# Interleaving the two directions' matmuls in the chunk recurrence `steps`, with a narrower state update, a different start of the output group and a new filler schedule `SL`

A Trainium2 kernel in Tile, reviewed for correctness before it was run.

## The reference

~~~python
import math
import jax, jax.numpy as jnp
from jax import lax
import numpy as np
D_MODEL = 1024
BATCH = 1
SEQ = 1024
DEPTH = 1
CTX_LEN = 256
GRID_W = 64
D_MIX = D_MODEL
D_CONV = D_MIX // 2
D_RWKV = D_MIX - D_CONV
RWKV_HEAD = 64
RWKV_HEADS = D_RWKV // RWKV_HEAD
W_LORA = 64
A_LORA = 64
G_LORA = 128
N_DIR = 2
D_FF = ((8 * D_MODEL // 3 + 127) // 128) * 128
PROJ = 3 * D_CONV + 3 * D_RWKV + W_LORA + A_LORA + G_LORA
RMS_EPS = 1e-6
GN_EPS = 64e-5
DECAY_SCALE = math.exp(-0.5)
kernel_name = "hybrid_conv_rwkv7_convffn_dit"
def rms_norm(x, g):
    xf = x.astype(jnp.float32)
    y = xf * lax.rsqrt(jnp.mean(xf * xf, axis=-1, keepdims=True) + RMS_EPS)
    return (y * g.astype(jnp.float32)).astype(x.dtype)
def modulate(h, shift, scale):
    return h * (1 + scale) + shift
def split_proj(p):
    sizes = (D_CONV, D_CONV, D_CONV, D_RWKV, D_RWKV, D_RWKV, W_LORA, A_LORA, G_LORA)
    idx = [int(i) for i in np.cumsum(sizes)[:-1]]
    return jnp.split(p, idx, axis=-1)
def shortconv1d(u, w):
    up = jnp.pad(u, ((0, 0), (1, 1), (0, 0)))
    return up[:, :-2] * w[0] + up[:, 1:-1] * w[1] + up[:, 2:] * w[2]
def dwconv_grid(u, w, b, rows, cols):
    bsz, t, ch = u.shape
    img = u.reshape(bsz, rows, cols, ch)
    out = lax.conv_general_dilated(img, w[:, :, None, :].astype(u.dtype), (1, 1), "SAME",
                                   dimension_numbers=("NHWC", "HWIO", "NHWC"),
                                   feature_group_count=ch)
    return out.reshape(bsz, t, ch) + b
def to_heads(t):
    return t.astype(jnp.float32).reshape(t.shape[0], t.shape[1], RWKV_HEADS, RWKV_HEAD)
def wkv_scan(state0, r, decay, kk, b, v, k, reverse):
    def step(S, inp):
        r_t, w_t, kk_t, b_t, v_t, k_t = inp
        sa = jnp.einsum("bhvk,bhk->bhv", S, kk_t)
        S = (S * w_t[:, :, None, :] - sa[..., None] * b_t[:, :, None, :]
             + v_t[..., None] * k_t[:, :, None, :])
        return S, jnp.einsum("bhvk,bhk->bhv", S, r_t)
    xs = tuple(jnp.swapaxes(t, 0, 1) for t in (r, decay, kk, b, v, k))
    S, ys = lax.scan(step, state0, xs, reverse=reverse)
    return S, jnp.swapaxes(ys, 0, 1)
def rwkv_scans(r, k, v, w_lo, a_lo, lp, init):
    kk = to_heads(k * lp["k_k"])
    kk = kk * lax.rsqrt(jnp.maximum(jnp.sum(kk * kk, axis=-1, keepdims=True), 1e-24))
    rh, vh = to_heads(r), to_heads(v)
    y_sum = None
    finals = []
    for d in range(N_DIR):
        decay = jnp.exp(-DECAY_SCALE * jax.nn.sigmoid(lp["w0"][d] + jnp.tanh(w_lo) @ lp["w_up"][d]))
        a = jax.nn.sigmoid(lp["a0"][d] + a_lo @ lp["a_up"][d])
        k_d = k * (1 + (a - 1) * lp["k_a"])
        state, y = wkv_scan(init[d], rh, to_heads(decay), kk, kk * to_heads(a), vh, to_heads(k_d),
                            reverse=(d == 1))
        y_sum = y if y_sum is None else y_sum + y
        finals.append(state)
    return y_sum, finals
def rwkv_output(y, r, k, v, g_lo, lp):
    bsz, t = y.shape[:2]
    mu = jnp.mean(y, axis=-1, keepdims=True)
    var = jnp.mean(jnp.square(y - mu), axis=-1, keepdims=True)
    yn = ((y - mu) * lax.rsqrt(var + GN_EPS)).reshape(bsz, t, D_RWKV) * lp["ln_g"] + lp["ln_b"]
    bonus = jnp.sum(to_heads(r) * to_heads(k) * lp["r_k"].astype(jnp.float32), axis=-1, keepdims=True) * to_heads(v)
    gate = jax.nn.sigmoid(g_lo) @ lp["g_up"]
    return ((yn + bonus.reshape(bsz, t, D_RWKV)) * gate).astype(r.dtype)
def mixer_block(h, lp, init, need_output):
    cb, cc, cx, r, k, v, w_lo, a_lo, g_lo = split_proj(h @ lp["w_in"])
    y, finals = rwkv_scans(r, k, v, w_lo, a_lo, lp, init)
    if not need_output:
        return None, finals
    y_conv = cb * shortconv1d(cc * cx, lp["conv_a_w"])
    y_rwkv = rwkv_output(y, r, k, v, g_lo, lp)
    return jnp.concatenate([y_conv, y_rwkv], axis=-1) @ lp["w_out"], finals
def conv_ffn(h, lp, rows, cols):
    gate, val = jnp.split(h @ lp["ffn_w_up"], 2, axis=-1)
    gate = dwconv_grid(gate, lp["ffn_conv_w"], lp["ffn_conv_b"], rows, cols)
    return (jax.nn.silu(gate) * val) @ lp["ffn_w_down"]
def setup_inputs(seed: int = 0) -> dict:
    key = jax.random.key(seed)
    ks = jax.random.split(key, 32)
    L, D = DEPTH, D_MODEL
    def nrm(k, shape, s):
        return jax.random.normal(k, shape, jnp.float32) * s
    return {
        "x": nrm(ks[0], (BATCH, SEQ, D), 1.0),
        "c": nrm(ks[1], (BATCH, D), 1.0),
        "ctx": nrm(ks[2], (BATCH, CTX_LEN, D), 1.0),
        "c_ctx": nrm(ks[3], (D,), 1.0),
        "ada_w": nrm(ks[4], (L, D, 6 * D), 0.5 * D ** -0.5),
        "ada_b": nrm(ks[5], (L, 6 * D), 0.01),
        "norm1_g": 1.0 + nrm(ks[6], (L, D), 0.1),
        "norm2_g": 1.0 + nrm(ks[7], (L, D), 0.1),
        "w_in": nrm(ks[8], (L, D, PROJ), D ** -0.5),
        "conv_a_w": nrm(ks[9], (L, 3, D_CONV), 3 ** -0.5),
        "rw_w0": nrm(ks[10], (L, N_DIR, D_RWKV), 0.5),
        "rw_w_up": nrm(ks[11], (L, N_DIR, W_LORA, D_RWKV), 0.5 * W_LORA ** -0.5),
        "rw_a0": nrm(ks[12], (L, N_DIR, D_RWKV), 0.5),
        "rw_a_up": nrm(ks[13], (L, N_DIR, A_LORA, D_RWKV), 0.5 * A_LORA ** -0.5),
        "rw_k_k": 0.85 + nrm(ks[14], (L, D_RWKV), 0.05),
        "rw_k_a": 1.0 + nrm(ks[15], (L, D_RWKV), 0.05),
        "rw_r_k": nrm(ks[16], (L, RWKV_HEADS, RWKV_HEAD), 0.1),
        "rw_g_up": nrm(ks[17], (L, G_LORA, D_RWKV), G_LORA ** -0.5),
        "rw_ln_g": 1.0 + nrm(ks[18], (L, D_RWKV), 0.1),
        "rw_ln_b": nrm(ks[19], (L, D_RWKV), 0.01),
        "w_out": nrm(ks[20], (L, D_MIX, D), D_MIX ** -0.5),
        "ffn_w_up": nrm(ks[21], (L, D, 2 * D_FF), D ** -0.5),
        "ffn_conv_w": nrm(ks[22], (L, 3, 3, D_FF), 1.0 / 3.0),
        "ffn_conv_b": nrm(ks[23], (L, D_FF), 0.01),
        "ffn_w_down": nrm(ks[24], (L, D_FF, D), D_FF ** -0.5),
        "final_g": 1.0 + nrm(ks[25], (D,), 0.1),
    }
def reference(x, c, ctx, c_ctx, ada_w, ada_b, norm1_g, norm2_g, w_in, conv_a_w,
              rw_w0, rw_w_up, rw_a0, rw_a_up, rw_k_k, rw_k_a, rw_r_k, rw_g_up, rw_ln_g, rw_ln_b,
              w_out, ffn_w_up, ffn_conv_w, ffn_conv_b, ffn_w_down, final_g):
    bsz = x.shape[0]
    rows = x.shape[1] // GRID_W
    zero_state = jnp.zeros((bsz, RWKV_HEADS, RWKV_HEAD, RWKV_HEAD), jnp.float32)
    for l in range(DEPTH):
        last = l == DEPTH - 1
        lp = {
            "w_in": w_in[l], "conv_a_w": conv_a_w[l], "w0": rw_w0[l], "w_up": rw_w_up[l],
            "a0": rw_a0[l], "a_up": rw_a_up[l], "k_k": rw_k_k[l], "k_a": rw_k_a[l],
            "r_k": rw_r_k[l], "g_up": rw_g_up[l], "ln_g": rw_ln_g[l], "ln_b": rw_ln_b[l],
            "w_out": w_out[l], "ffn_w_up": ffn_w_up[l], "ffn_conv_w": ffn_conv_w[l],
            "ffn_conv_b": ffn_conv_b[l], "ffn_w_down": ffn_w_down[l],
        }
        mod = jax.nn.silu(c) @ ada_w[l] + ada_b[l]
        sh1, sc1, g1, sh2, sc2, g2 = [m[:, None, :] for m in jnp.split(mod, 6, axis=-1)]
        csh1, csc1, cg1, csh2, csc2, cg2 = jnp.split(jax.nn.silu(c_ctx) @ ada_w[l] + ada_b[l], 6, axis=-1)
        hc = modulate(rms_norm(ctx, norm1_g[l]), csh1, csc1)
        out_c, ctx_states = mixer_block(hc, lp, (zero_state, zero_state), not last)
        hx = modulate(rms_norm(x, norm1_g[l]), sh1, sc1)
        out_x, _ = mixer_block(hx, lp, ctx_states, True)
        x = x + g1 * out_x
        hx = modulate(rms_norm(x, norm2_g[l]), sh2, sc2)
        x = x + g2 * conv_ffn(hx, lp, rows, GRID_W)
        if not last:
            ctx = ctx + cg1 * out_c
            hc = modulate(rms_norm(ctx, norm2_g[l]), csh2, csc2)
            ctx = ctx + cg2 * conv_ffn(hc, lp, 1, ctx.shape[1])
    return rms_norm(x, final_g)
_drawn_inputs = setup_inputs
def setup_inputs(seed=0):
    import zlib
    import numpy as np
    out = dict(_drawn_inputs(seed))
    spreads = {}
    factors = {'ctx': 8.0,
     'c_ctx': 8.0,
     'ada_b': 3.781,
     'rw_w0': 2.974,
     'rw_w_up': 7.774,
     'rw_k_k': 56.182,
     'rw_k_a': 8.0,
     'rw_ln_g': 5.422,
     'rw_ln_b': 58.955,
     'ffn_conv_b': 33.278}
    for name, (base, spread) in spreads.items():
        noise = np.random.default_rng([zlib.crc32(name.encode()), seed]).standard_normal(out[name].shape)
        drawn = base * np.exp(spread * noise) if base else spread * noise
        out[name] = __import__('jax').numpy.asarray(drawn.astype(out[name].dtype))
    for name, factor in factors.items():
        out[name] = (out[name] * factor).astype(out[name].dtype)
    return out
~~~

## The kernel before

This version passed the check below.

Parts that the change does not touch are left out, as marked.

~~~python
import math
from contextlib import ExitStack
import concourse.bass as bass
import concourse.tile as tile
from concourse import mybir
from concourse._compat import with_exitstack
F32 = mybir.dt.float32
F32R = mybir.dt.float32r
AF = mybir.ActivationFunctionType
ALU = mybir.AluOpType
PSUM = bass.MemoryType.PSUM
DRAM = bass.MemoryType.DRAM
D = 1024
T = 1024
CTX = 256
TT = T + CTX
NT = TT // 128
FF = 2816
NF = FF // 128
CH = 64
HALF_DECAY = 0.5 * math.exp(-0.5)
STG, WR, RB = 3, 1, 4
NM, NH = 2, 3
TORD = (4, 3, 5, 2, 6, 1, 7, 0)
TAIL = {10: "m3 m4", 11: "o3 o4 h3 h4", 12: "m2 m5", 13: "o2 o5 h2 h5", 14: "m1 m6", 15: "o1 h1 o6 h6", 16: "m0 m7", 17: "o0 o7", 18: "h0 h7"}
SL = ((0, 1, 1, 1),) * 10 + ((2, 2, 2, 2),) * 6
RC = 9
EI = 3
FAST, FQ = (0, 7), (1,)
B5 = dict(pm=(5, 7), px=(0, 4), ph=(4, 0))
YT = 3
IB = 2
XB, XT = 2, 3
PN1 = (5,)
NA = 17
XO = "xx0300301131x123222x"
AE = (0, 1, 0, 1, 0, 0, 1, 0)
# ... lines 38 to 43 left out
CL, AR = 2, 3
PJ1 = (1, 2, 3)
C_ID, C_MASK, C_SUM8, C_HS, C_ONE = 0, 128, 640, 672, 674
NCONST = 676
def host_consts():
# ... lines 49 to 51 left out
    i = np.arange(64)
    lt = (i[:, None] < i[None, :]).astype(np.float32)
    le = (i[:, None] <= i[None, :]).astype(np.float32)
    for d in range(2):
        kr = le if d == 0 else le.T
# ... lines 57 to 81 left out
):
    nc = tc.nc
    V, A, G, PE, SY = nc.vector, nc.scalar, nc.gpsimd, nc.tensor, nc.sync
    PQ = G
    E1, E2, E3, ES = G, G, V, V
    F1, F2, F3, F4 = (V, G), G, G, G
    GA = (A.copy, V.tensor_copy)
    def sp(hi, lo, src):
        A.copy(hi, src)
        G.tensor_tensor(out=lo, in0=src, in1=hi.bitcast(F32), op=ALU.subtract)
    cp = ctx_.enter_context(tc.tile_pool(name="cp", bufs=1, side="left"))
    dr = ctx_.enter_context(tc.tile_pool(name="dr", bufs=1, space=DRAM))
    psum = ctx_.enter_context(tc.tile_pool(name="psum", bufs=1, space=PSUM, reuse_waits="tile"))
    class Banks:
        def __init__(self, **use):
            self.use, self.n = use, dict.fromkeys(use, 0)
        def tile(self, shape, dtype, name, tag=None, bufs=None):
# ... lines 99 to 101 left out
            return psum.tile(shape, dtype, name=name, tag=f"bank{b}", bufs=1)
    cst = cp.tile([128, NCONST], F32, name="cst")
    SY.dma_start(cst, consts)
    ident = cst[:, C_ID:C_ID + 128]
    prm = cp.tile([128, 292], F32, name="prm")
    P_N1, P_N2, P_KK, P_KA, P_RK, P_CW, P_FB, P_FW, P_LB, P_AB = 0, 8, 16, 20, 24, 28, 40, 62, 260, 276
    kac = cp.tile([128, 4], F32, name="kac")
    modc = cp.tile([128, 4, 8, 2], F32, name="modc")
    gs1 = cp.tile([128, 8, 2], F32, name="gs1")
    gs2 = cp.tile([128, 8], F32, name="gs2")
    ccs = cp.tile([128, 8, 2], F32, name="ccs")
    eps6, epsg = 1e-6, 64e-5
    kd_ = dr.tile([4, 128, TT], F32, name="k_dram")
    arc = dr.tile([2, 2, 128, 4, 2, CH], F32, name="arc_dram")
    ard = dr.tile([2, NT, 2, 128, 4, 2 * CH], F32, name="ar_dram")
    xrd = dr.tile([2, NT, 2, 128, 8, CH], F32, name="xr_dram")
    xad = dr.tile([NT // 2, 128, 2, 4, 8, CH], F32, name="xa_dram")
    kbd = dr.tile([2, NT, 2, 128, 512], F32, name="kb_dram")
    xld = dr.tile([128, 2, TT], F32, name="xl_dram")
    lud = dr.tile([4, 128, 2, 3, 128], F32, name="lu_dram")
    kkd = dr.tile([4, 128, TT], F32, name="kk_dram")
    rd = dr.tile([4, 128, T], F32, name="r_dram")
    vd = dr.tile([NT, 128, 512], F32, name="v_dram")
    sgd = dr.tile([128, T], F32, name="sg_dram")
    yd = dr.tile([8, 128, 512], F32, name="y_dram")
    ycd = dr.tile([2, 4, 128, T], F32, name="yc_dram")
    gd = [dr.tile([1, D], F32, name=f"g_dram{i}") for i in range(2)]
    x2d = dr.tile([8, 128, D], F32, name="x2_dram")
    def rstd_of(pool, ss, n, scale, eps):
        v = pool.tile([128, n], F32, name="rvar", bufs=2)
        V.tensor_scalar(out=v, in0=ss, scalar1=scale, scalar2=eps, op0=ALU.mult, op1=ALU.add)
        return newton(pool, v, n)
    def newton(pool, v, n):
        r = pool.tile([128, n], F32, name="rstd", bufs=2)
        A.activation(r, v, AF.Sqrt)
        r2 = pool.tile([128, n], F32, name="rstd2", bufs=2)
# ... lines 138 to 143 left out
    hxp = sh.enter_context(tc.tile_pool(name="hxp", bufs=1, side="right", reuse_waits="tile"))
    ww = sh.enter_context(tc.tile_pool(name="ww", bufs=1, side="right", reuse_waits="tile"))
    bon = cp.tile([128, 8, 8], F32, name="bon")
    sg_ = sh.enter_context(tc.tile_pool(name="stg", bufs=1, side="right", reuse_waits="tile"))
    ss_ = ExitStack()
    md = ss_.enter_context(tc.tile_pool(name="md", bufs=1, side="left", reuse_waits="tile"))
    hsr = md.tile([128, 4, 2], F32, name="hsr")
    pcs = md.tile([128, 2, 4, 2 * NT], F32, name="pcs")
    shc = ExitStack()
    hcp = shc.enter_context(tc.tile_pool(name="hcp", bufs=1, side="right", reuse_waits="tile"))
    segs3 = ((0, CTX, 1), (CTX, 512, 0), (CTX + 512, 512, 0))
    hxt = {}
    def seg_tile(g, q, b, dt):
        n = segs3[g][1]
        return (hxp if g else hcp).tile([128, 4, n], dt, name="hx", tag=f"h{g}{q}{b}", bufs=1)
# ... lines 159 to 162 left out
    with ExitStack() as s2:
        np_ = s2.enter_context(tc.tile_pool(name="np", bufs=1, side="left", reuse_waits="tile"))
        pp = Banks(pada=(0, 1), padv=(7,), ph=(2, 3, 4, 5), pcol=(6,))
        ccr = np_.tile([128, 8, 2], F32, name="ccr")
# ... lines 167 to 170 left out
        def load_x(i):
            xt = np_.tile([128, D], F32, name="xt", tag="araw", bufs=NA)
            SY.dma_start(xt, ctx[0, i * 128:(i + 1) * 128, :] if i < 2 else x[0, (i - 2) * 128:(i - 1) * 128, :])
            xts.append(xt)
        adas = {}
        acc = [np_.tile([128, 512], F32, name=f"aacc{t}") for t in range(2)]
        def load_ada(ci, q):
            raw = np_.tile([128, D], F32, name="araw", bufs=NA).rearrange("p (k n) -> p k n", k=2)
            SY.dma_start(raw, ada_w[0, :, ci * 512:(ci + 1) * 512].rearrange("(p k) n -> p k n", k=8)[:, 2 * q:2 * q + 2, :])
            if q == 0:
                adas[ci] = pp.tile([128, 512], F32, name="pada", tag="padv" if ci == 3 else "pada", bufs=2)
            ps = adas[ci]
            bias = prm[:, P_AB + 4 * ci:P_AB + 4 * ci + 4].unsqueeze(2).to_broadcast([128, 4, 2])
            if ci == 3:
                for kk_ in range(2):
                    for t in range(2):
                        k, z = 2 * q + kk_, acc[t]
                        if k == 0:
                            V.tensor_scalar(out=z, in0=raw[:, kk_, :], scalar1=ccs[:, k, t:t + 1], scalar2=None, op0=ALU.mult)
                        else:
                            V.scalar_tensor_tensor(out=z, in0=raw[:, kk_, :], scalar=ccs[:, k, t:t + 1], in1=z, op0=ALU.mult, op1=ALU.add)
                if q == 3:
                    for b in range(4):
                        for t in range(2):
                            o = ps[:, 2 * b + t:2 * b + t + 1]
                            PE.matmul(o, acc[t][:, 128 * b:128 * b + 128], cst[:, C_ONE:C_ONE + 1], start=True, stop=True)
                    V.tensor_tensor(out=modc[:, 1, 4:8, :], in0=ps[:, 0:8].rearrange("p (b t) -> p b t", t=2), in1=bias, op=ALU.add)
# ... lines 198 to 201 left out
            if q == 3:
                rows = np_.tile([2, 512], F32, name="arows", bufs=2)
                V.tensor_copy(rows, ps[0:2, :])
                pc = pp.tile([128, 512], F32, name="pcol", tag="pcol", bufs=1)
# ... lines 206 to 208 left out
        ss = np_.tile([128, NT], F32, name="ss")
        junk = np_.tile([128, D], mybir.dt.bfloat16, name="junk", bufs=1)
        raws = {(0, 0): seg_tile(0, 1, 1, F32), (0, 1): np_.tile([128, 4, CTX], F32, name="xr0"),
                (1, 0): seg_tile(2, 0, 0, F32), (1, 1): seg_tile(2, 0, 1, F32),
                (2, 0): seg_tile(2, 1, 1, F32), (2, 1): np_.tile([128, 4, 512], F32, name="xr2")}
        def norm_x(i):
# ... lines 215 to 219 left out
            for q in range(2):
                ph = pp.tile([128, 4, 128], F32, name="ph", tag="ph", bufs=4)
# ... lines 222 to 224 left out
        pr = np_.tile([128, 3, 128], F32, name="pr")
# ... lines 226 to 239 left out
        pt = pp.tile([128, 512], F32, name="ptr", tag="pcol", bufs=1)
# ... lines 241 to 280 left out
    def load_w(col):
        raw = ww.tile([128, 8, 128], F32, name="wraw", bufs=WR)
        SY.dma_start(raw, w_in[0, :, col:col + 128].rearrange("(k p) n -> p k n", p=128))
        hi = ww.tile([128, 8, 128], F32R, name="whi", bufs=2)
        lo = ww.tile([128, 8, 128], F32R, name="wlo", bufs=2)
        sp(hi, lo, raw)
        wq.append((col, hi, lo))
    def proj(pp, col, with_ctx, bufs):
# ... lines 289 to 293 left out
        pts = [pp.tile([128, 512], F32, name="pj", tag="pj", bufs=bufs) for _ in segs]
# ... lines 295 to 302 left out
    def stg():
        return sg_.tile([128, 512], F32, name="stg", bufs=STG)
    sa = ExitStack()
    ad = sa.enter_context(tc.tile_pool(name="ad", bufs=1, side="right", reuse_waits="tile"))
    kn_ = ExitStack()
    kn = kn_.enter_context(tc.tile_pool(name="kn", bufs=1, side="right", reuse_waits="tile"))
    kkr = kn.tile([128, 4, TT], F32, name="kkr")
    for t0, n, p in proj(pp, 3072, True, 6):
        tw = kn.tile([64, 512], F32, name="tw", bufs=1)
        xl = kn.tile([128, 2, 512], F32R, name="xl", bufs=2)
# ... lines 313 to 318 left out
    for d in range(2):
        lus = kn.tile([128, 3, 512], F32R, name="lus", bufs=1)
# ... lines 321 to 335 left out
    def unit_k():
        bc8f = kn.tile([8, 512], F32, name="bc8f", tag="sm", bufs=1)
        SY.dma_start(bc8f, bcast)
        bc8 = kn.tile([8, 512], F32R, name="bc8")
        A.copy(bc8, bc8f)
        s8 = kn.tile([128, 32], F32R, name="s8")
        A.copy(s8, cst[:, C_SUM8:C_SUM8 + 32])
        for t0, nt in ((0, 2), (2, 4), (6, 4)):
            n, sl = 128 * nt, slice(128 * t0, 128 * (t0 + nt))
            psm = pp.tile([128, 512], F32, name="psm", tag="pn", bufs=2)
            for j in range(4):
                sq = kn.tile([128, 512], F32, name="sq", bufs=2)
                sqh = kn.tile([128, 2, 512], F32R, name="sqh", bufs=2)
# ... lines 349 to 353 left out
            sm = kn.tile([8, 512], F32, name="sm", bufs=1)
            V.tensor_scalar(out=sm[:, :n], in0=psm[0:8, :n], scalar1=1e-24, scalar2=None, op0=ALU.max)
            pst = pp.tile([128, 512], F32, name="pst", tag="pn", bufs=2)
            for q in range(nt):
                PE.transpose(pst[:, 8 * q:8 * q + 8], sm[:, 128 * q:128 * q + 128], ident[0:8, 0:8])
            rv = kn.tile([128, 8 * nt], F32, name="rv", bufs=2)
            V.tensor_copy(rv, pst[:, :8 * nt])
            rn = newton(kn, rv, 8 * nt)
            prn = pp.tile([128, 512], F32, name="prn", tag="pn", bufs=2)
            for q in range(nt):
                PE.transpose(prn[0:8, 128 * q:128 * q + 128], rn[:, 8 * q:8 * q + 8], ident)
            rs_ = [kn.tile([8, 512], F32R, name=f"rn{i}", tag=f"rn{i}", bufs=1)[:, :n] for i in range(2)]
            A.copy(rs_[0], prn[0:8, :n])
            V.tensor_tensor(out=rs_[1], in0=prn[0:8, :n], in1=rs_[0].bitcast(F32), op=ALU.subtract)
            for j in range(4):
                pb = pp.tile([128, 512], F32, name="pb", tag="pl", bufs=2)
# ... lines 370 to 374 left out
    def v_cols(j):
        for t0, n, p in proj(pp, 2560 + 128 * j, True, 6):
            vt = stg()
            A.copy(vt[:, :n], p[:, :n])
            vm = stg().rearrange("p (t n) -> p t n", n=128)
            nt = n // 128
            pv = pp.tile([128, 512], F32, name="pv", tag="pv", bufs=2)
# ... lines 382 to 385 left out
    def ada_rest():
        kinds = {4: ("row", 0), 5: ("row", 0), 6: ("col", 2), 7: ("col", 2), 8: ("col", 3), 9: ("col", 3), 10: ("row", 1), 11: ("row", 1)}
        for ci in range(4, 12):
            src = ada_w[0, :, ci * 512:(ci + 1) * 512].rearrange("(p k) n -> p k n", k=8)
            row = ad.tile([1, 512], F32, name="arow", bufs=2)
            SY.dma_start(row, ada_b[0:1, ci * 512:(ci + 1) * 512])
            acc = [ad.tile([128, 512], F32, name=f"acc{e}", bufs=2) for e in range(2)]
            for k in range(8):
                if k % 2 == 0:
                    raw = ad.tile([128, 2, 512], F32, name="araw", bufs=AR)
# ... lines 396 to 404 left out
            ps = pa_.tile([128, 512], F32, name="pada", tag="pa", bufs=2)
            one = cst[:, C_ONE:C_ONE + 1]
            half, (what, i) = ci % 2, kinds[ci]
            if what == "col":
                for b in range(4):
                    for e in range(2):
                        PE.matmul(ps[:, b:b + 1], acc[e][:, 128 * b:128 * b + 128], one, start=(e == 0), stop=False)
                    PE.matmul(ps[:, b:b + 1], row[:, 128 * b:128 * b + 128], one[0:1, :], start=False, stop=True)
                V.tensor_copy(modc[:, i, 4 * half:4 * half + 4, 0], ps[:, 0:4])
            else:
                for e in range(2):
                    PE.matmul(ps[0:1, :], one, acc[e], start=(e == 0), stop=(e == 1))
                V.tensor_tensor(out=row, in0=ps[0:1, :], in1=row, op=ALU.add)
                SY.dma_start(gd[i][:, 512 * half:512 * half + 512], row)
            yield
        V.scalar_tensor_tensor(out=gs2, in0=modc[:, 3, :, 0], scalar=1.0, in1=prm[:, P_N2:P_N2 + 8], op0=ALU.add, op1=ALU.mult)
# ... lines 421 to 423 left out
    for o in OR1.split():
        if o == "u":
            next(un)
        elif o == "a":
            next(ada_, None)
        elif o == "x":
            next(un, None)
            kn_.close()
        elif o[0] == "k":
# ... lines 433 to 439 left out
    wp = sh.enter_context(tc.tile_pool(name="wp", bufs=1, side="right", reuse_waits="tile"))
    st = ss_.enter_context(tc.tile_pool(name="st", bufs=1, side="left", reuse_waits="tile"))
    sx = ExitStack()
    dq = sx.enter_context(tc.tile_pool(name="dq", bufs=2, side="left", reuse_waits="tile"))
    NP = 256
    rst = md.tile([128, NP], F32, name="rst")
# ... lines 446 to 448 left out
    NB = [2]
    b4 = lambda z: z.rearrange("p (t c n) -> p t c n", c=2, n=CH)
    def decays(pp, pieces):
        for ti in pieces:
            t0, n, nt, lat = 128 * ti, NP, NP // 128, ti > 1
            xl = dq.tile([128, 2, NP], F32R, name="dxl", bufs=1)
            SY.dma_start(xl.bitcast(F32), xld[:, :, t0:t0 + n])
            xa = groups[ti] = dq.tile([128, 2, 4, 8, CH], F32, name="xa")
            for j in range(4):
                lu = dq.tile([128, 2, 3, 128], F32R, name="lu")
                SY.dma_start(lu.bitcast(F32), lud[j])
                k = dq.tile([128, NP], F32, name="dk")
                SY.dma_start(k, kd_[j, :, t0:t0 + n])
                kk = dq.tile([128, NP], F32, name="dkk")
                SY.dma_start(kk, kkd[j, :, t0:t0 + n])
                if lat:
                    rt = dq.tile([128, NP], F32, name="dr")
                    SY.dma_start(rt, rd[j, :, t0 - CTX:t0 - CTX + n])
                    rk = dq.tile([128, NP], F32, name="rk", bufs=1)
                    G.tensor_tensor(out=rk, in0=rt, in1=k, op=ALU.mult)
                    pbn = pp.tile([128, 512], F32, name="pbn", tag="pl", bufs=2)
                    for q in range(2):
                        PE.matmul(pbn[:, 2 * q:2 * q + 2], rk[:, 128 * q:128 * q + 128], hsr[:, j, :], start=True, stop=True)
                    V.tensor_copy(bon[:, ti - 2:ti, 2 * j:2 * j + 2], pbn[:, 0:4].rearrange("p (t e) -> p t e", e=2))
                for d in range(2):
                    e, last = (0, CH) if d == 0 else (CH, 0)
                    o1, o0 = (1, 0) if d == 0 else (0, 1)
                    rev = lambda z: z if d == 0 else z[:, :, :, ::-1]
                    p = pp.tile([128, 2, NP], F32, name="plo", tag="pl", bufs=2)
                    lo = []
                    for i in range(2):
                        r = slice(64 * i, 64 * i + 64)
                        PE.matmul(p[:, i, :], lu[:, d, i, :], xl[:, i, :], start=True, stop=False)
                        PE.matmul(p[:, i, :], lu[r, d, 2, :], xl[r, i, :], start=False, stop=True)
                        o = dq.tile([128, NP], F32, name=("sw", "da")[i], bufs=NB[0])
                        c_ = P_LB + 8 * i + 4 * d + j
                        A.activation(o, p[:, i, :], AF.Tanh, scale=0.5, bias=prm[:, c_:c_ + 1])
                        lo.append(o)
                    sw, a = lo
                    ES.tensor_scalar(out=sw, in0=sw, scalar1=1.0, scalar2=None, op0=ALU.add)
                    if d == 0:
                        V.tensor_tensor_scan(sw, rst, sw, 0.0, ALU.mult, ALU.add)
                    else:
                        V.tensor_tensor_scan(sw[:, ::-1], rst, sw[:, ::-1], 0.0, ALU.mult, ALU.add)
                    P = dq.tile([128, 2 * nt, CH + 1], F32, name="P", bufs=NB[0])
                    p4 = lambda o: P[:, :, o:o + CH].rearrange("p (t c) n -> p t c n", c=2)
                    G.memset(P[:, :, e:e + 1], 1.0)
                    A.activation(P[:, :, o1:o1 + CH], sw.rearrange("p (b t) -> p b t", t=CH), AF.Exp, scale=-HALF_DECAY)
                    A.activation(sw, sw, AF.Exp, scale=HALF_DECAY)
                    G.tensor_copy(pcs[:, d, j, 2 * ti:2 * ti + 2 * nt], P[:, :, last])
                    arO = dq.tile([128, nt, 4, CH], F32, name="arO", bufs=NB[0])
                    kbO = dq.tile([128, nt, 4, CH], F32, name="kbO", bufs=NB[0])
# ... lines 501 to 503 left out
                    bb = dq.tile([128, NP], F32, name="db", bufs=1)
# ... lines 505 to 513 left out
                    if lat:
                        xrO = dq.tile([128, nt, 2, 2 * CH], F32, name="xrO", bufs=NB[0])
                    w = 2 * CH if lat else CH
                    mk = lambda c0: cst[:, C_MASK + 256 * d:C_MASK + 256 * d + 256].rearrange("p (c n) -> p c n", c=2)[:, :, c0:c0 + CH].unsqueeze(2).to_broadcast([128, 2, nt, CH])
                    for h in range(2):
                        px = pp.tile([128, 2, nt, 128], F32, name="px", tag="px", bufs=2)
                        r = slice(64 * h, 64 * h + 64)
                        for ch in range(2):
                            s_ = slice(0, 2) if ch == 0 else slice(3, 1, -1)
                            for i in range(nt):
                                rhs = arO[r, i, s_, :] if lat else arO[r, i, 1 + ch, :]
                                PE.matmul(px[:, ch, i, 0:w], kbO[r, i, 2 * ch:2 * ch + 2, :].rearrange("p s n -> p (s n)"), rhs, start=True, stop=True)
                        V.tensor_tensor(out=xa[:, :, 2 * d:2 * d + 2, 2 * j + h, :], in0=px[:, :, :, w - CH:w], in1=mk(CH), op=ALU.mult)
                        if lat:
                            V.tensor_tensor(out=xrO[:, :, :, CH * h:CH * h + CH].rearrange("p t c n -> p c t n"), in0=px[:, :, :, 0:CH], in1=mk(0), op=ALU.mult)
                    pt = pp.tile([128, nt, 2, 128], F32, name="pt", tag="px", bufs=2)
# ... lines 530 to 532 left out
                    kbT = dq.tile([128, nt, 2, 128], F32, name="kbT", bufs=NB[0])
                    A.mul(kbT, pt, 0.5)
                    if lat:
                        SY.dma_start(xrd[d, ti:ti + nt, :, :, 2 * j:2 * j + 2, :].rearrange("t c p e n -> p t c (e n)"), xrO)
# ... lines 537 to 541 left out
    for d in range(2):
        S0 = st.tile([128, 4, 128], F32, name=f"S{d}")
        G.memset(S0, 0.0)
        Sd.append(S0)
    yts, before = {}, [None, None]
    class Chunk:
        def __init__(self, pool, d, t, ch):
            self.d, self.t, self.ch, self.has_y = d, t, ch, t >= 2
            self.pc = before[d]
            before[d] = pcs[:, d, :, 2 * t + ch:2 * t + ch + 1]
            self.xa = pool.tile([128, 8, CH], F32, name="cxa")
            SY.dma_start(self.xa, xad[t // 2, :, ch, 2 * d + t % 2])
            self.kbt = pool.tile([128, 512], F32, name="ckb")
            SY.dma_start(self.kbt, kbd[d, t, ch])
            if self.has_y:
                self.ar = pool.tile([128, 4, 2 * CH], F32, name="car")
                SY.dma_start(self.ar, ard[d, t, ch])
                self.xr = pool.tile([128, 8, CH], F32, name="cxr")
                SY.dma_start(self.xr, xrd[d, t, ch])
            else:
                self.ar = pool.tile([128, 4, 2 * CH], F32, name="car")[:, :, 0:CH]
                SY.dma_start(self.ar, arc[d, t, :, :, ch, :])
            if self.pc is not None:
                F3.tensor_tensor(out=self.ar, in0=self.ar, in1=self.pc.to_broadcast(list(self.ar.shape)), op=ALU.mult)
    def invert(pp, ti_):
        xa = groups[ti_]
        row = lambda ch, q: slice(64 * (1 - ch) + 32 * q, 64 * (1 - ch) + 32 * q + 32)
        sub = lambda ch, q, q2: xa[row(ch, q), ch, :, :, 32 * q2:32 * q2 + 32].rearrange("p u h t -> p (u h) t")
        xb = dq.tile([128, 32, 32], F32, name="xb", bufs=IB)
        for ch in range(2):
# ... lines 572 to 574 left out
        ti = dq.tile([128, 32, 32], F32, name="ti", bufs=IB)
        tmp = dq.tile([128, 240], F32, name="tmp", bufs=IB)
# ... lines 577 to 587 left out
        xr = dq.tile([128, 32, 32], F32, name="xr", tag="xb", bufs=IB)
        V.transpose(out=xr.rearrange("p n t -> p t n"), in_=ti)
        rti = dq.tile([128, 32, 32], F32, name="rti", bufs=IB)
        V.transpose(out=rti.rearrange("p n s -> p s n"), in_=ti.rearrange("p t s -> p s t"))
        for ch in range(2):
            for q in range(2):
                GA[q](sub(ch, q, q), xr[row(ch, q)])
        yield
        qs = dq.tile([128, 32, 32], F32, name="qs", tag="ti", bufs=IB)
        for h0 in (0, 16):
            pq = pp.tile([128, 16, 32], F32, name="pq", tag="pq", bufs=1)
            for ch in range(2):
                b0 = 64 * (1 - ch)
                for i in range(16):
                    PE.matmul(pq[row(ch, 1), i, :], sub(ch, 0, 1)[:, h0 + i, :], rti[row(ch, 0), h0 + i, :], start=True, stop=True)
                A.copy(qs[row(ch, 1), h0:h0 + 16, :], pq[row(ch, 1)])
        for h0 in (0, 16):
            pr_ = pp.tile([128, 16, 32], F32, name="pr", tag="pq", bufs=1)
            for ch in range(2):
                for i in range(16):
                    PE.matmul(pr_[row(ch, 0), i, :], qs[row(ch, 1), h0 + i, :], xr[row(ch, 1), h0 + i, :], start=True, stop=True)
                A.copy(sub(ch, 0, 1)[:, h0:h0 + 16, :], pr_[row(ch, 0)])
        for ch in range(2):
            for d in range(2):
                SY.dma_start(xad[ti_ // 2, :, ch, 2 * d:2 * d + 2], xa[:, ch, 2 * d:2 * d + 2])
        yield
    pend, last = [], [None, None]
    def fill(ins, n):
        last[0] = ins
        with tc.issue_after(ins.ins):
# ... lines 618 to 623 left out
    def steps(pool, pairs, pp, bufs, sl=(0, 0, 0, 0)):
        cx = []
        rh = pool.tile([128, 512], F32, name="rh", bufs=1)
        for d, t, ch in pairs:
            u = Chunk(pool, d, t, ch)
            v0 = 64 * ch
            u0 = 64 - v0
            vu = pool.tile([128, 512], F32, name="vu")
            SY.dma_start(vu[v0:v0 + 64, :], vd[t, v0:v0 + 64, :])
            cx.append((u, v0, u0, vu, Sd[d]))
        rys = []
        half = lambda z, i: z[:, 256 * i:256 * i + 256]
        for u, v0, u0, vu, S in cx:
            ry = pp.tile([128, 4, 128], F32, name="ry", tag="ry", bufs=bufs)
            ry8 = ry.rearrange("p j (e v) -> p (j e) v", e=2)
            for h in range(8):
                PE.matmul(ry8[u0:u0 + 64, h, :], u.xa[v0:v0 + 64, h, :], vu[v0:v0 + 64, 64 * h:64 * h + 64], start=(h == 0), stop=False, skip_group_check=True)
            if u.has_y:
                PE.matmul(ry8[v0:v0 + 64, 0, :], u.xr[v0:v0 + 64, 0, :], vu[v0:v0 + 64, 0:64], start=True, stop=False, skip_group_check=True)
            for j in range(4):
                o = ry[:, j, :] if u.has_y else ry[u0:u0 + 64, j, :]
                m = PE.matmul(o, u.ar[:, j, :], S[:, j, :], start=False, stop=True, skip_group_check=True)
            fill(m, sl[0])
            ryf = ry[u0:u0 + 64].rearrange("p j n -> p (j n)")
            A.copy(half(rh[u0:u0 + 64], 0), half(ryf, 0))
            V.tensor_copy(half(rh[u0:u0 + 64], 1), half(ryf, 1))
            rys.append((ry, ry8))
        for u, v0, u0, vu, S in cx:
            pu = pp.tile([128, 4, 128], F32, name="pu", tag="pu", bufs=bufs)
            pu8 = pu.rearrange("p j (e v) -> p (j e) v", e=2)
            for h in range(8):
                m = PE.matmul(pu8[u0:u0 + 64, h, :], u.xa[u0:u0 + 64, h, :], rh[u0:u0 + 64, 64 * h:64 * h + 64], start=True, stop=True)
            fill(m, sl[1])
            puf = pu[u0:u0 + 64].rearrange("p j n -> p (j n)")
            A.mul(half(vu[u0:u0 + 64], 0), half(puf, 0), -1.0)
            V.tensor_scalar(out=half(vu[u0:u0 + 64], 1), in0=half(puf, 1), scalar1=-1.0, scalar2=None, op0=ALU.mult)
        for u, v0, u0, vu, S in cx:
            if u.pc is not None:
                F2.tensor_tensor(out=S, in0=S, in1=u.pc.to_broadcast([128, 4, 128]), op=ALU.mult)
            ps = pp.tile([128, 4, 128], F32, name="ps", tag="pu", bufs=bufs)
            for j in range(4):
                m = PE.matmul(ps[:, j, :], u.kbt[:, 128 * j:128 * j + 128], vu[:, 128 * j:128 * j + 128], start=True, stop=True)
            fill(m, sl[2])
            for e in range(2):
                r = slice(64 * e, 64 * e + 64)
                V.tensor_tensor(out=S[r, :, r], in0=ps[r, :, r], in1=S[r, :, r], op=ALU.add)
        for (u, v0, u0, vu, S), (ry, ry8) in zip(cx, rys):
            if not u.has_y:
                continue
            for h in range(8):
                r = slice(0, 128) if h else slice(u0, u0 + 64)
                m = PE.matmul(ry8[v0:v0 + 64, h, :], u.xr[r, h, :], vu[r, 64 * h:64 * h + 64], start=False, stop=True, skip_group_check=True)
            fill(m, sl[3])
            t = u.t - 2
            first = (u.d == 0) == (t < 4)
            if (t, first) not in yts:
                yt = pool.tile([128, 512], F32, name="yt", bufs=YT)
                yts[(t, first)] = [yt, 0]
                if not first:
                    SY.dma_start(yt, yd[t])
            e_ = yts[(t, first)]
            ys = e_[0][v0:v0 + 64, :]
            yr = ry[v0:v0 + 64].rearrange("p j n -> p (j n)")
            if first:
                A.copy(ys, yr)
            else:
                V.tensor_tensor(out=ys, in0=yr, in1=ys, op=ALU.add)
            e_[1] += 1
            if e_[1] == 2:
                SY.dma_start(yd[t], e_[0])
    ppc = Banks(px=B1[0], pj=B1[1], pl=B1[2], pq=B1[3], ry=B1[4], pu=B1[4])
    def r_and_gate():
        for j in range(4):
            for t0, n, p in proj(ppc, 1536 + 128 * j, False, 6):
                rt = stg()
                A.copy(rt, p)
                SY.dma_start(rd[j, :, t0 - CTX:t0 - CTX + n], rt)
            yield
        for t0, n, p in proj(ppc, 3200, False, 4):
            sgt = stg()
            A.activation(sgt, p, AF.Sigmoid)
            SY.dma_start(sgd[:, t0 - CTX:t0 - CTX + n], sgt)
        yield
    def conv_group():
        for j in range(4):
            u = wp.tile([128, T + 2], F32, name="cu", bufs=1)
            V.memset(u[:, 0:1], 0.0)
            V.memset(u[:, T + 1:T + 2], 0.0)
            for t0, n, p in proj(ppc, 512 + 128 * j, False, 4):
                A.copy(u[:, 1 + t0 - 256:1 + t0 - 256 + n], p)
            yield
            for t0, n, p in proj(ppc, 1024 + 128 * j, False, 4):
                sl = u[:, 1 + t0 - 256:1 + t0 - 256 + n]
                V.tensor_tensor(out=sl, in0=p, in1=sl, op=ALU.mult)
            y = wp.tile([128, T], F32, name="cy", bufs=1)
            V.tensor_scalar(out=y, in0=u[:, 0:T], scalar1=prm[:, P_CW + j:P_CW + j + 1], scalar2=None, op0=ALU.mult)
            for w in (1, 2):
                V.scalar_tensor_tensor(out=y, in0=u[:, w:w + T], scalar=prm[:, P_CW + 4 * w + j:P_CW + 4 * w + j + 1], in1=y, op0=ALU.mult, op1=ALU.add)
            yield
            for t0, n, p in proj(ppc, 128 * j, False, 4):
                sl = y[:, t0 - 256:t0 - 256 + n]
                V.tensor_tensor(out=sl, in0=p, in1=sl, op=ALU.mult)
                for i in range(2):
                    h_ = stg().bitcast(F32R)
                    if i == 0:
                        hi = h_
                        A.copy(hi, sl)
                    else:
                        G.tensor_tensor(out=h_, in0=sl, in1=hi.bitcast(F32), op=ALU.subtract)
# ... lines 733 to 750 left out
    sx.close()
    pp = Banks(pa=B3, ry=(2, 3), pu=(1, 6), **B4)
    srB = ExitStack()
    ring = srB.enter_context(tc.tile_pool(name="ring", bufs=RB, side="right", reuse_waits="tile"))
    sa = ExitStack()
    cp_ = sa.enter_context(tc.tile_pool(name="co", bufs=1, side="right", reuse_waits="tile"))
    sh2 = ExitStack()
    h2p = sh2.enter_context(tc.tile_pool(name="h2p", bufs=1, side="left", reuse_waits="tile"))
    h2 = [[h2p.tile([128, 8, 512], F32R, name=f"h2{hf}{i}") for i in range(2)] for hf in range(2)]
    so = ExitStack()
    ow = so.enter_context(tc.tile_pool(name="ow", bufs=1, side="left", reuse_waits="tile"))
    gb1 = cp_.tile([128, D], F32, name="gb1")
    SY.dma_start(gb1, gd[0].to_broadcast([128, D]))
    def w_load(pool, k, e):
        hl = [pool.tile([128, D], F32R, name=f"w{'hl'[i]}{k}") for i in range(2)]
        raw = cp_.tile([128, D], F32, name="xo", bufs=XB)
        SY.dma_start(raw, w_out[0, 128 * k:128 * k + 128, :])
        e.tensor_tensor(out=raw, in0=raw, in1=gb1, op=ALU.mult)
        A.copy(hl[0], raw)
        e.tensor_tensor(out=hl[1], in0=raw, in1=hl[0].bitcast(F32), op=ALU.subtract)
        return hl
    def product(po, hl, w, sl):
        for k in range(4):
            for a_, b_, f, l in ((0, 0, True, False), (0, 1, False, False), (1, 0, False, True)):
                m = PE.matmul(po, hl[:, a_, k, :], w[k][b_][:, sl], start=(k == 0 and f), stop=(k == 3 and l))
            last[1] = m
            yield
    def conv_out():
        wc = [w_load(cp_, k, F4) for k in range(4)]
        for t in TORD:
            hl = cp_.tile([128, 2, 4, 128], F32R, name="chl", bufs=CL)
            for i in range(2):
                SY.dma_start(hl[:, i].bitcast(F32), ycd[i, :, :, 128 * t:128 * t + 128].rearrange("j p n -> p j n"))
            xt = cp_.tile([128, D], F32, name="xo", bufs=XB)
            SY.dma_start(xt, x[0, 128 * t:128 * t + 128, :])
            for nh in range(2):
                sl = slice(512 * nh, 512 * nh + 512)
                po = pp.tile([128, 512], F32, name="pco", tag="pa", bufs=2)
                yield from product(po, hl, wc, sl)
# ... lines 790 to 792 left out
    def mix(t):
        y = op.tile([128, 512], F32, name="y", bufs=NM)
        vt = op.tile([128, 512], F32, name="vt", bufs=NM)
        SY.dma_start(y, yd[t])
        SY.dma_start(vt, vd[t + 2])
        sgt = op.tile([128, 128], F32, name="sgt", bufs=NM)
        SY.dma_start(sgt, sgd[:, 128 * t:128 * t + 128])
        hl = op.tile([128, 2, 4, 128], F32R, name="chl", bufs=NH)
        y3 = y.rearrange("p (h n) -> p h n", n=64)
        v3 = vt.rearrange("p (h n) -> p h n", n=64)
        mu = op.tile([128, 8], F32, name="mu", bufs=2)
        V.tensor_reduce(out=mu, in_=y3, axis=mybir.AxisListType.X, op=ALU.add)
        V.tensor_scalar(out=mu, in0=mu, scalar1=1.0 / 64, scalar2=None, op0=ALU.mult)
        V.tensor_tensor(out=y3, in0=y3, in1=mu.unsqueeze(2).to_broadcast([128, 8, 64]), op=ALU.subtract)
        sq = op.tile([128, 8, 64], F32, name="ysq", bufs=2)
        A.activation(sq, y3, AF.Square)
        vr = op.tile([128, 8], F32, name="vr", bufs=2)
# ... lines 810 to 816 left out
        pg = pp.tile([128, 512], F32, name="pg", tag="px", bufs=2)
        PE.matmul(pg, sgt, gup, start=True, stop=True)
        V.tensor_tensor(out=y, in0=pg, in1=y, op=ALU.mult)
        yield
        py = pp.tile([128, 4, 128], F32, name="py", tag="px", bufs=2)
        for j in range(4):
            PE.transpose(py[:, j, :], y[:, 128 * j:128 * j + 128], ident)
        yield
        A.copy(hl[:, 0], py)
        V.tensor_tensor(out=hl[:, 1], in0=py, in1=hl[:, 0].bitcast(F32), op=ALU.subtract)
        tiles[t] = [None, hl]
    def outp(t):
        hl = tiles[t][1]
        xt = tiles[t][0] = op.tile([128, D], F32, name="xt", bufs=XT)
        SY.dma_start(xt, x2d[t])
        for nh in range(2):
            sl = slice(512 * nh, 512 * nh + 512)
            po = pp.tile([128, 512], F32, name="po", tag="pm", bufs=2)
            yield from product(po, hl, wr, sl)
            V.tensor_tensor(out=xt[:, sl], in0=po, in1=xt[:, sl], op=ALU.add)
        SY.dma_start(x2d[t], xt)
        s_ = op.tile([128, 2], F32, name="s_", bufs=2)
        for nh in range(2):
            sq = op.tile([128, 512], F32, name="osq", bufs=2)
            A.activation(sq, xt[:, 512 * nh:512 * nh + 512], AF.Square, accum_out=s_[:, nh:nh + 1])
        V.tensor_tensor(out=s_[:, 0:1], in0=s_[:, 0:1], in1=s_[:, 1:2], op=ALU.add)
        rs = rstd_of(op, s_[:, 0:1], 1, 1.0 / D, eps6)
        V.tensor_scalar(out=xt, in0=xt, scalar1=rs, scalar2=None, op0=ALU.mult)
    def to_h2(t):
        xt, _ = tiles[t]
        hf, c0 = TPOS[t]
        for q in range(2):
            ph = pp.tile([128, 4, 128], F32, name="ph2", tag="ph", bufs=2)
            h32 = op.tile([128, 4, 128], F32, name="h232", bufs=2)
# ... lines 851 to 865 left out
    TPOS = {t: (0, 128 * (t - 2)) if 2 <= t < 6 else (1, 128 * (t if t < 2 else t - 4)) for t in range(8)}
# ... lines 867 to 875 left out
    for r in range(16):
# ... lines 877 to 879 left out
        if r == RC:
# ... lines 881 to 883 left out
            op = so.enter_context(tc.tile_pool(name="op", bufs=1, side="left", reuse_waits="tile"))
            lng = op.tile([128, 2, 512], F32, name="lng")
            gup = op.tile([128, 512], F32, name="gup")
# ... lines 887 to 890 left out
    fw_ = ctx_.enter_context(tc.tile_pool(name="fw", bufs=1, side="right", reuse_waits="tile"))
# ... lines 892 to 899 left out
    def banks():
        npair[0] += 1
        return [pp.tile([128, 512], F32, name="pf", tag=("pu", "ry", "pm", "px")[npair[0] % 4], bufs=2) for _ in range(2)]
    def load_split(pool, src, shape, bufs, n):
        raw = fw_.tile(shape, F32, name="fraw", bufs=2)
        SY.dma_start(raw, src)
        hi = pool.tile(shape, F32R, name=f"{n}hi", bufs=bufs)
        lo = pool.tile(shape, F32R, name=f"{n}lo", bufs=bufs)
# ... lines 908 to 933 left out
    ap_ = ctx_.enter_context(tc.tile_pool(name="ap", bufs=1, side="right", reuse_waits="tile"))
    su = ExitStack()
    up = su.enter_context(tc.tile_pool(name="up", bufs=1, side="right", reuse_waits="tile"))
    PIECES = ((0, 0, 512, 256), (1, 0, 256, 0), (1, 256, 256, 768))
    acts = {}
    for f in (1, 0, *range(2, NF)):
# ... lines 940 to 945 left out
        gp = up.tile([128, 18, 66], F32, name="gp", bufs=2)
# ... lines 947 to 951 left out
        acc = up.tile([128, 16, 64], F32, name="acc", bufs=2)
# ... lines 953 to 961 left out
        act = ap_.tile([128, T], F32, name=f"act{f}")
# ... lines 963 to 969 left out
    dp = ctx_.enter_context(tc.tile_pool(name="dp", bufs=1, side="left", reuse_waits="tile"))
    ep = ctx_.enter_context(tc.tile_pool(name="ep", bufs=1, side="right", reuse_waits="tile"))
    fgb = ep.tile([128, D], F32, name="fgb")
    SY.dma_start(fgb, final_g.unsqueeze(0).to_broadcast([128, D]))
    gb2 = ep.tile([128, D], F32, name="gb2")
    SY.dma_start(gb2, gd[1].to_broadcast([128, D]))
    def down_load(f, th):
        pool, bufs, n = (fw_, 2, "f") if f < 2 else (dp, 5, "d")
        w = load_split(pool, ffn_w_down[0, 128 * f:128 * f + 128, :], [128, D], bufs, n)
        hl = dp.tile([128, 2, 512], F32R, name="ahl", bufs=5)
# ... lines 980 to 990 left out
    for th in range(2):
# ... lines 992 to 999 left out
        for q in range(4):
# ... lines 1001 to 1004 left out
            xt = ep.tile([128, D], F32, name="xt3", bufs=4)
            SY.dma_start(xt, x2d[t])
            s_ = ep.tile([128, 2], F32, name="sf", bufs=2)
            for nh in range(2):
                sl = slice(512 * nh, 512 * nh + 512)
                tmp = ep.tile([128, 512], F32, name="dtmp", bufs=2)
# ... lines 1011 to 1023 left out
_INS = ['x', 'c', 'ctx', 'c_ctx', 'ada_w', 'ada_b', 'norm1_g', 'norm2_g', 'w_in', 'conv_a_w',
        'rw_w0', 'rw_w_up', 'rw_a0', 'rw_a_up', 'rw_k_k', 'rw_k_a', 'rw_r_k', 'rw_g_up', 'rw_ln_g', 'rw_ln_b',
        'w_out', 'ffn_w_up', 'ffn_conv_w', 'ffn_conv_b', 'ffn_w_down', 'final_g']
_OUTS = [((1, 1024, 1024), 'float32')]
def kernel(**inputs):
# ... lines 1029 to 1037 left out
    for name in _INS + ["consts", "bcast"]:
        a = _np.ascontiguousarray(inputs[name])
        arrays[f"in_{name}_dram"] = a
        args.append(nc.dram_tensor(f"in_{name}_dram", a.shape, _mybir.dt.from_np(a.dtype), kind="ExternalInput").ap())
    for i, (shape, dtype) in enumerate(_OUTS):
        dt = _mybir.dt.from_np(_np.dtype(dtype))
        args.append(nc.dram_tensor(f"out_{i}_dram", shape, dt, kind="ExternalOutput").ap())
# ... lines 1045 to 1050 left out
~~~

## The change

The change puts the forward and backward chunks' independent 64-row matmuls next to each other, so that they fall on different parts of the PE array and can overlap. Each direction's PSUM evacuation becomes one whole instruction, on ScalarE for direction 0 and VectorE for direction 1, instead of two halves. The state update computes only the diagonal 64×64 head blocks that are used. A two-column zero matmul opens the output accumulation, so that head 0 takes the same full-K product as the other heads. `SL` is retuned because filler work is now issued once per stage rather than once per chunk.

~~~diff
--- before.py
+++ after.py
@@ -22,9 +22,9 @@
 STG, WR, RB = 3, 1, 4
 NM, NH = 2, 3
 TORD = (4, 3, 5, 2, 6, 1, 7, 0)
 TAIL = {10: "m3 m4", 11: "o3 o4 h3 h4", 12: "m2 m5", 13: "o2 o5 h2 h5", 14: "m1 m6", 15: "o1 h1 o6 h6", 16: "m0 m7", 17: "o0 o7", 18: "h0 h7"}
-SL = ((0, 1, 1, 1),) * 10 + ((2, 2, 2, 2),) * 6
+SL = ((3, 2, 0, 1),) * 10 + ((4, 4, 4, 4),) * 6
 RC = 9
 EI = 3
 FAST, FQ = (0, 7), (1,)
 B5 = dict(pm=(5, 7), px=(0, 4), ph=(4, 0))
@@ -542,8 +542,10 @@
     for d in range(2):
         S0 = st.tile([128, 4, 128], F32, name=f"S{d}")
         G.memset(S0, 0.0)
         Sd.append(S0)
+    zero = st.tile([128, 2], F32, name="zero")
+    G.memset(zero, 0.0)
     yts, before = {}, [None, None]
     class Chunk:
         def __init__(self, pool, d, t, ch):
             self.d, self.t, self.ch, self.has_y = d, t, ch, t >= 2
@@ -631,50 +633,54 @@
             vu = pool.tile([128, 512], F32, name="vu")
             SY.dma_start(vu[v0:v0 + 64, :], vd[t, v0:v0 + 64, :])
             cx.append((u, v0, u0, vu, Sd[d]))
         rys = []
-        half = lambda z, i: z[:, 256 * i:256 * i + 256]
-        for u, v0, u0, vu, S in cx:
+        for _ in cx:
             ry = pp.tile([128, 4, 128], F32, name="ry", tag="ry", bufs=bufs)
-            ry8 = ry.rearrange("p j (e v) -> p (j e) v", e=2)
-            for h in range(8):
+            rys.append((ry, ry.rearrange("p j (e v) -> p (j e) v", e=2)))
+        both = list(zip(cx, rys))
+        for h in range(8):
+            for (u, v0, u0, vu, S), (ry, ry8) in both:
                 PE.matmul(ry8[u0:u0 + 64, h, :], u.xa[v0:v0 + 64, h, :], vu[v0:v0 + 64, 64 * h:64 * h + 64], start=(h == 0), stop=False, skip_group_check=True)
+        for (u, v0, u0, vu, S), (ry, ry8) in both:
             if u.has_y:
-                PE.matmul(ry8[v0:v0 + 64, 0, :], u.xr[v0:v0 + 64, 0, :], vu[v0:v0 + 64, 0:64], start=True, stop=False, skip_group_check=True)
+                PE.matmul(ry8[v0:v0 + 64, 0, 0:2], u.xr[v0:v0 + 64, 0, :], zero[v0:v0 + 64, :], start=True, stop=False, skip_group_check=True)
+        for (u, v0, u0, vu, S), (ry, ry8) in both:
             for j in range(4):
                 o = ry[:, j, :] if u.has_y else ry[u0:u0 + 64, j, :]
                 m = PE.matmul(o, u.ar[:, j, :], S[:, j, :], start=False, stop=True, skip_group_check=True)
-            fill(m, sl[0])
             ryf = ry[u0:u0 + 64].rearrange("p j n -> p (j n)")
-            A.copy(half(rh[u0:u0 + 64], 0), half(ryf, 0))
-            V.tensor_copy(half(rh[u0:u0 + 64], 1), half(ryf, 1))
-            rys.append((ry, ry8))
-        for u, v0, u0, vu, S in cx:
-            pu = pp.tile([128, 4, 128], F32, name="pu", tag="pu", bufs=bufs)
-            pu8 = pu.rearrange("p j (e v) -> p (j e) v", e=2)
-            for h in range(8):
-                m = PE.matmul(pu8[u0:u0 + 64, h, :], u.xa[u0:u0 + 64, h, :], rh[u0:u0 + 64, 64 * h:64 * h + 64], start=True, stop=True)
-            fill(m, sl[1])
+            (A.copy, V.tensor_copy)[u.d](rh[u0:u0 + 64], ryf)
+        fill(m, sl[0])
+        pus = [pp.tile([128, 4, 128], F32, name="pu", tag="pu", bufs=bufs) for _ in cx]
+        for h in range(8):
+            for (u, v0, u0, vu, S), pu in zip(cx, pus):
+                o = pu.rearrange("p j (e v) -> p (j e) v", e=2)[u0:u0 + 64, h, :]
+                m = PE.matmul(o, u.xa[u0:u0 + 64, h, :], rh[u0:u0 + 64, 64 * h:64 * h + 64], start=True, stop=True)
+        fill(m, sl[1])
+        for (u, v0, u0, vu, S), pu in zip(cx, pus):
             puf = pu[u0:u0 + 64].rearrange("p j n -> p (j n)")
-            A.mul(half(vu[u0:u0 + 64], 0), half(puf, 0), -1.0)
-            V.tensor_scalar(out=half(vu[u0:u0 + 64], 1), in0=half(puf, 1), scalar1=-1.0, scalar2=None, op0=ALU.mult)
+            if u.d == 0:
+                A.mul(vu[u0:u0 + 64], puf, -1.0)
+            else:
+                V.tensor_scalar(out=vu[u0:u0 + 64], in0=puf, scalar1=-1.0, scalar2=None, op0=ALU.mult)
         for u, v0, u0, vu, S in cx:
             if u.pc is not None:
                 F2.tensor_tensor(out=S, in0=S, in1=u.pc.to_broadcast([128, 4, 128]), op=ALU.mult)
-            ps = pp.tile([128, 4, 128], F32, name="ps", tag="pu", bufs=bufs)
-            for j in range(4):
-                m = PE.matmul(ps[:, j, :], u.kbt[:, 128 * j:128 * j + 128], vu[:, 128 * j:128 * j + 128], start=True, stop=True)
-            fill(m, sl[2])
+            ps = pp.tile([128, 4, 64], F32, name="ps", tag="pu", bufs=bufs)
+            for h in range(8):
+                m = PE.matmul(ps[64 * (h % 2):64 * (h % 2) + 64, h // 2, :], u.kbt[:, 64 * h:64 * h + 64], vu[:, 64 * h:64 * h + 64], start=True, stop=True)
             for e in range(2):
                 r = slice(64 * e, 64 * e + 64)
-                V.tensor_tensor(out=S[r, :, r], in0=ps[r, :, r], in1=S[r, :, r], op=ALU.add)
-        for (u, v0, u0, vu, S), (ry, ry8) in zip(cx, rys):
-            if not u.has_y:
-                continue
-            for h in range(8):
-                r = slice(0, 128) if h else slice(u0, u0 + 64)
-                m = PE.matmul(ry8[v0:v0 + 64, h, :], u.xr[r, h, :], vu[r, 64 * h:64 * h + 64], start=False, stop=True, skip_group_check=True)
+                V.tensor_tensor(out=S[r, :, r], in0=ps[r], in1=S[r, :, r], op=ALU.add)
+        fill(m, sl[2])
+        both = [z for z in both if z[0][0].has_y]
+        for h in range(8):
+            for (u, v0, u0, vu, S), (ry, ry8) in both:
+                m = PE.matmul(ry8[v0:v0 + 64, h, :], u.xr[:, h, :], vu[:, 64 * h:64 * h + 64], start=False, stop=True, skip_group_check=True)
+        if both:
             fill(m, sl[3])
+        for (u, v0, u0, vu, S), (ry, ry8) in both:
             t = u.t - 2
             first = (u.d == 0) == (t < 4)
             if (t, first) not in yts:
                 yt = pool.tile([128, 512], F32, name="yt", bufs=YT)
~~~

## The check

The check is the build for the chip, then a run in the instruction-level simulator with its race detector on. The run must end, and the outputs must be finite and agree with the reference within bounds. The ways it can end:

A. it passes
B. a data race: two accesses to the same memory (SBUF, PSUM or DRAM) that nothing orders, a PSUM bank conflict among them
C. a semaphore race: a wait that different increments can meet, or an increment or clear that is not ordered with a wait and can change what the wait sees
D. deadlock or hang: instructions wait on each other for ever, whether the build finds the cycle, the simulator stops, or the run times out
E. NaN or inf turns up in an output or on the way
F. wrong values: finite, but they differ from the reference by more than the check allows
G. a read of memory that was never written or still holds another tile's data, or an access out of bounds
H. the build refuses the kernel: no space, an operand or instruction that the hardware rules do not allow, or a check of the builder such as low-precision accumulation
I. the chip stops the program with an error

## The review, before the run

**Written bits in `ry` (most delicate).** In each `ry` bank, the u half is opened by `start=(h == 0)`. Heads 1–7 then find clear bits and overwrite.

The v half is opened by the matmul into `ry8[v0:v0+64, 0, 0:2]` with `zero` and `start=True`. By the Trainium skill's PSUM page, that clears the whole 2 KiB bank, but only on the quadrants written. The u half is 64 other partitions, so its sums survive.

The following `u.ar` matmuls with `start=False` add to 0 in columns 0–1 and overwrite columns 2–511 of the v half. They add everywhere on the u half. The old code already mixed set and clear columns in the j=0 instruction, 64 and 64. All 512 columns of both halves are written before they are read.

**Head 0.** The old code put the v part in the opening matmul and the u part at the end. The new code does both at the end with `u.xr[:, h, :]` and `vu[:, 64 * h:64 * h + 64]`. Both halves of `xr` and `vu` are loaded or written by then. Nothing is counted twice, because the opener now contributes 0.

**State update.** Old `ps[r, :, r]` for j, e is `kbt` block h=2j+e transposed times `vu` block h. The new code puts that at partition `64 * (h % 2)`, index `h // 2`, and adds `ps[r]` into `S[r, :, r]`; both are [64, 4, 64]. K=128, M=64 with an output at partition 64 was already used by the final `xr` matmuls. Each product has `start=True` and accumulates nothing, so clearing neighbours' bits is harmless. The off-diagonal blocks of S stay 0.

**Banks in the latent rounds.** `ry=(2, 3), pu=(1, 6)` gives ry0→2, ry1→3, pu0→1, pu1→6, ps0→1, ps1→6. Both `ry` tiles stay live to the end, and nothing else in the chain takes banks 2 and 3. ps0 follows the evacuation of pu0, which it also needs through `vu`. The smaller `ps` shares a tag sized to the largest tile.

**Banks in the context steps (least trusted).** The printed `ppc` gives `ry` and `pu` the same `B1[4]`, whose length is not shown; whether the context steps run on it is not printed. Chunks with `has_y` could not run on it even before, since `ry` would have to outlive `pu`. So at most context chunks can use it.

With two banks the order is plain. With one bank, ry1's first write waits for ry0's release. ry0's remaining matmuls and its copy to `rh` do not depend on ry1, and a slot is taken at first write, so the scheduler can run them first. The fills there take the default `(0, 0, 0, 0)`, so they bring in no filler. That closes as serialisation, not a cycle.

**`rh`, one buffer.** The two directions run opposite `ch`, so they use opposite halves. The old code needed the same. Whole-half copies by A or V replace the two half copies, and Tile tracks the reads by PE.

**Fillers.** Old per round: 2·(0+1+1+1)=6 and 2·8=16. New: 3+2+0+1=6 and 4·4=16. Progress at each round boundary, including `RC` and the `TAIL` entries, is unchanged. `issue_after` edges point back to an earlier `m`, so program order remains a valid order.

**`zero`.** It is memset in full on GpSimd and lives in `st` beside S. It costs 8 bytes per partition, 32 after padding. SBUF is tight: my count of the visible tiles after `RC` is about 210,000 of about 212,800 bytes, with some tiles hidden. A 32-byte overflow is possible but unlikely.

**Other points found safe.**
- `half` has no remaining use in `steps`.
- `both` is filtered on `z[0][0].has_y`, and the y code still unpacks `u, v0, u0, vu, S, ry`.
- `yt` allocation order is unchanged.
- The GpSimd scaling of S follows the `ar` matmuls and precedes the V add.
- Numerics change only by head 0's summation order. `0 * xr` is finite, since `xr` was already multiplied into the output.
- All eight `ps` matmuls of a chunk are traced before V's adds, and Tile serializes the same-bank pairs of PE and V within the tile.

Chances: A 86%, B 2%, C 1%, D 4%, E 1%, F 2%, G 1%, H 3%, I 0%.

Forecast: A.

## The result

The version passed the check. It also gave the right result on a Trainium2 chip.

## Which parts matter

Each of these was run through the same check:

- the change without its part at lines 663 to 677 (from `ps = pp.tile([128, 4, 128], F32, name="ps", tag="pu", bufs=bufs)`) of the kernel before: gave wrong values ("output 0 (1, 1024, 1024): relative error 2.895e-01 (under 2e-2 is asked for); farthest at (0, 749, 277): 0.4250512421131134 for -3.927135467529297")

## Why

**Head 0 of the output group is the place that decides.** In the kernel before, the product of `u.xr` and `vu` for head 0 was split. The opener `PE.matmul(ry8[v0:v0 + 64, 0, :], u.xr[v0:v0 + 64, 0, :], vu[v0:v0 + 64, 0:64], start=True, ...)` supplied the v rows. The closing loop supplied only the u rows, through `r = slice(0, 128) if h else slice(u0, u0 + 64)`.

The change makes the opener multiply by `zero`, so it contributes 0. The closing matmul now uses `u.xr[:, h, :]` and `vu[:, 64 * h:64 * h + 64]` for every head, so the v rows of head 0 are added exactly once. The run without the part that starts at the `ps` tile shows the small slip. It keeps the zero opener but restores the old closing slice, so the v rows of head 0 are never added, and the check reports a relative error of 2.895e-01.

That run also restores the old `ps` update and the per-chunk fills. The old update is the same arithmetic. The fills would be issued at a different pace, 3+2+2·0+2·1 = 7 and 4+4+2·4+2·4 = 24 instead of 6 and 16. The missing product suffices to make values wrong. The run does not exclude a second contribution from the pace.

**The written bits.** The opener still has to clear the v half's bits in its bank. The PSUM page of the Trainium skill states that a starting matmul clears bits over the whole 2 KiB bank, on the 32-partition quadrants it writes. The opener writes the 64 partitions at `v0`, so two columns are enough to clear all 512 there, and the sums at `u0` keep their bits.

The `u.ar` matmuls with `start=False` then add to zero in columns 0 and 1, overwrite the rest of the v half, and add on the u half. With `start=False` on the opener, old bits could let stale sums in (not run).

**Interleaved 64-row matmuls.** In the latent rounds `ry=(2, 3), pu=(1, 6)` gives the two directions separate banks, so one direction's `start=True` cannot clear the other's bits. The same page warns of different row tiles writing one bank and quadrant at once; separate banks keep that away.

**The one `rh` tile.** Both copies into `rh[u0:u0 + 64]` precede all `pu` matmuls, so the two directions must use opposite halves. The kernel before had the same order and passed, which supports this although the list of pairs is not printed.

**The narrower update.** With h = 2j + e, the block at partition `64 * (h % 2)` and index `h // 2` is the old diagonal block `ps[r, :, r]`. The shapes of `ps[r]` and `S[r, :, r]` agree at [64, 4, 64]. Swapping the remainder and the quotient would misplace heads and, from h = 4 on, address past partition 127 (not run).

**Filler.** If a round passes one entry of `SL` and steps two latent chunks, it still asks for 3+2+0+1 = 6, and later 4·4 = 16, the same as 2·(0+1+1+1) and 2·8. The retuned schedule is therefore tied to moving the fills outside the per-chunk loops.

**Not settled.** The length of `B1[4]`, the body of `fill` and the callers' `sl` are not printed. The pass shows that the context steps neither lock up nor go wrong, but not by what bank layout. No timing is shown, so the gain from overlap is open.

## On a chip

A simulator pass alone leaves open whether concurrent row tiles in PSUM and the chip's written bits per quadrant behave as modelled; the PSUM page of the Trainium skill describes both. Here the version also gave the right result on a Trainium2 chip, which closes the question of values for the run made, while speed rests on nothing shown.

## The review in hindsight

The forecast of A was right. The deciding step was the paragraph on head 0: "The new code does both at the end", followed by "Nothing is counted twice, because the opener now contributes 0." The run with the later part restored agrees that the two edits belong together, since with the zero opener alone the v rows of the head-0 product are lost.

The written-bits paragraph also held, because it separated the columns a matmul writes from the columns whose bits it clears.

One real weakness lies in the context steps. "The fills there take the default `(0, 0, 0, 0)`" is stated as a fact, although only the default in the signature of `steps` is printed and not the call. The one-bank case likewise rests on how the scheduler would order ready work. The pass agrees with that conclusion but does not prove its route.

## What to carry to other kernels

When a change moves a term of a PSUM accumulation from the opening matmul to a later one, check both ends together: each partial product must be added exactly once, and the run with only one end changed gave wrong values. With `skip_group_check=True` on the group's matmuls, as here, an opener may have fewer columns than its group, because on trn2 it clears bits over the whole bank on the quadrants it writes. The openers of a group must together still cover every quadrant of it and leave the bits of other open sums alone. When filler calls move out of a per-chunk loop, recount the total per round.
